# A change to a kernel

A Trainium2 kernel in Tile. Each change is traced through the code before it is run; then its result is given, and at the end why.

## The inputs

From the reference program:

~~~python
D_MODEL = 1024
BATCH = 1
SEQ = 1024
DEPTH = 2
CHUNK = 64
Q_BLOCK = 128
ROPE_THETA = 500000.0
NORM_EPS = 1e-6
N_MIXERS = 2
DA_HEADS = 8
DA_HEAD_DIM = D_MODEL // (2 * DA_HEADS)
DA_ROT = DA_HEAD_DIM // 4
MLA_HEADS = 16
MLA_Q_RANK = 384
MLA_KV_RANK = 256
MLA_NOPE = 64
MLA_ROPE = 32
MLA_V = 64
FFN_HIDDEN = 2816
CONV_WIDTH = 3
N_DA_LAYERS = (DEPTH + N_MIXERS - 1) // N_MIXERS
N_MLA_LAYERS = DEPTH // N_MIXERS
kernel_name = "hybrid_diffattn_mla_convffn"
_drawn_inputs = setup_inputs
def setup_inputs(seed: int = 0) -> dict:
    key = jax.random.key(seed)
    ks = jax.random.split(key, 24)
    f32 = jnp.float32
    def nrm(k, shape, scale):
        return jax.random.normal(k, shape, f32) * scale
    def gain(k, shape):
        return 1.0 + 0.01 * jax.random.normal(k, shape, f32)
    mla_in = MLA_Q_RANK + MLA_KV_RANK + MLA_ROPE
    return {
        "x": jax.random.normal(ks[0], (BATCH, SEQ, D_MODEL), f32),
        "attn_norm_g": gain(ks[1], (DEPTH, D_MODEL)),
        "ffn_norm_g": gain(ks[2], (DEPTH, D_MODEL)),
        "da_w_qkv": nrm(ks[3], (N_DA_LAYERS, D_MODEL, 3 * D_MODEL), D_MODEL ** -0.5),
        "da_lam_q1": nrm(ks[4], (N_DA_LAYERS, DA_HEAD_DIM), 0.1),
        "da_lam_k1": nrm(ks[5], (N_DA_LAYERS, DA_HEAD_DIM), 0.1),
        "da_lam_q2": nrm(ks[6], (N_DA_LAYERS, DA_HEAD_DIM), 0.1),
        "da_lam_k2": nrm(ks[7], (N_DA_LAYERS, DA_HEAD_DIM), 0.1),
        "da_subln_g": gain(ks[8], (N_DA_LAYERS, 2 * DA_HEAD_DIM)),
        "da_w_o": nrm(ks[9], (N_DA_LAYERS, D_MODEL, D_MODEL), D_MODEL ** -0.5),
        "mla_w_in": nrm(ks[10], (N_MLA_LAYERS, D_MODEL, mla_in), D_MODEL ** -0.5),
        "mla_q_norm_g": gain(ks[11], (N_MLA_LAYERS, MLA_Q_RANK)),
        "mla_kv_norm_g": gain(ks[12], (N_MLA_LAYERS, MLA_KV_RANK)),
        "mla_w_uq": nrm(ks[13], (N_MLA_LAYERS, MLA_Q_RANK, MLA_HEADS * (MLA_NOPE + MLA_ROPE)), MLA_Q_RANK ** -0.5),
        "mla_w_ukv": nrm(ks[14], (N_MLA_LAYERS, MLA_KV_RANK, MLA_HEADS * (MLA_NOPE + MLA_V)), MLA_KV_RANK ** -0.5),
        "mla_w_o": nrm(ks[15], (N_MLA_LAYERS, MLA_HEADS * MLA_V, D_MODEL), (MLA_HEADS * MLA_V) ** -0.5),
        "ffn_w_up": nrm(ks[16], (DEPTH, D_MODEL, 2 * FFN_HIDDEN), D_MODEL ** -0.5),
        "ffn_conv_w": nrm(ks[17], (DEPTH, CONV_WIDTH, 2 * FFN_HIDDEN), CONV_WIDTH ** -0.5),
        "ffn_conv_b": nrm(ks[18], (DEPTH, 2 * FFN_HIDDEN), 0.01),
        "ffn_w_down": nrm(ks[19], (DEPTH, FFN_HIDDEN, D_MODEL), FFN_HIDDEN ** -0.5),
        "final_norm_g": gain(ks[20], (D_MODEL,)),
    }
def setup_inputs(seed=0):
    import zlib
    import numpy as np
    out = dict(_drawn_inputs(seed))
    spreads = {}
    factors = {'attn_norm_g': 3.952,
     'ffn_norm_g': 6.366,
     'da_subln_g': 7.177,
     'mla_q_norm_g': 8.0,
     'mla_kv_norm_g': 21.677,
     'ffn_conv_b': 6.612,
     'final_norm_g': 34.883}
    for name, (base, spread) in spreads.items():
        noise = np.random.default_rng([zlib.crc32(name.encode()), seed]).standard_normal(out[name].shape)
        drawn = base * np.exp(spread * noise) if base else spread * noise
        out[name] = __import__('jax').numpy.asarray(drawn.astype(out[name].dtype))
    for name, factor in factors.items():
        out[name] = (out[name] * factor).astype(out[name].dtype)
    return out
~~~

## The kernel

This version passes the check below. Parts that the changes do not touch are left out, as marked.

~~~python
from contextlib import ExitStack
from types import SimpleNamespace
import numpy as np
import concourse.bass as bass
import concourse.tile as tile
from concourse import mybir
from concourse.masks import make_identity
F32 = mybir.dt.float32
F32R = mybir.dt.float32r
AF = mybir.ActivationFunctionType
ALU = mybir.AluOpType
AX = mybir.AxisListType
PSUM = bass.MemoryType.PSUM
DRAM = bass.MemoryType.DRAM
P = 128
S = 1024
D = 1024
NT = S // P
KD = D // P
EPS = 1e-6
NEG = -3.0e38
DA_HEADS = 8
DA_ROT = 16
LAMBDA_INIT = 0.8 - 0.6 * float(np.exp(-0.3 * 0))
MLA_HEADS = 16
Q_RANK = 384
KV_RANK = 256
MLA_ROPE = 32
MLA_SCALE = (64 + 32) ** -0.5
FFN = 2816
NF = FFN // P
def blocks(n, step=512):
    return [(a, min(step, n - a)) for a in range(0, n, step)]
class Ring:
    def __init__(self, k, *places):
        self.k, self.places, self.n = k, places, 0
    def __call__(self, shape, dt=F32):
        place = self.places[self.n % len(self.places)]
        self.n += 1
        return self.k.at(place, shape, dt)
class Trunk:
    def __init__(self, tc, ctx, a):
        self.tc, self.nc, self.ctx, self.a = tc, tc.nc, ctx, a
        pool = lambda name, **kw: ctx.enter_context(tc.tile_pool(name=name, bufs=1, **kw))
        self.const = pool("const")
        self.sm = pool("sm")
        self.mem = pool("mem")
        self.ps = pool("ps", space=PSUM)
        self.dr = pool("dr", space=DRAM)
        self.n = 0
        for kind, count, size in (("s", 14, 2048), ("u", 16, 1024), ("h", 12, 512)):
            for i in range(count):
                self.at(f"{kind}{i}", [P, size])
    def name(self, s):
        self.n += 1
        return f"{s}_{self.n}"
    def t(self, pool, tag, shape, bufs, dt=F32):
        return pool.tile(shape, dt, tag=tag, bufs=bufs, name=self.name(tag))
    def at(self, place, shape, dt=F32):
        if isinstance(place, str):
            return self.t(self.mem, place, shape, 1, dt)
        size = int(np.prod(shape[1:]))
        piece = place[: shape[0], :size]
        if dt != F32:
            piece = piece.bitcast(dt)
        if len(shape) == 3:
            piece = piece.rearrange("p (a b) -> p a b", b=shape[2])
        return piece
    def ring(self, *places):
        return Ring(self, *places)
    def cut(self, place, size=1024):
        tile = self.at(place, [P, 2048])
        return [tile[:, i : i + size] for i in range(0, 2048, size)]
    def stat(self, w=1):
        return self.t(self.sm, f"st{w}", [P, w], 16)
    def big(self):
        return self.t(self.ps, "S", [P, 1024], 2)
    def bank(self, tag="b"):
        return self.t(self.ps, tag, [P, 512], 1 if tag == "u" else 3)
    def mm3(self, out, lh, ll, rh, rl, first, last):
        mm = self.nc.tensor.matmul
        mm(out, lh, rl, start=first, stop=False)
        mm(out, lh, rh, start=False, stop=False)
        mm(out, ll, rh, start=False, stop=last)
    def hi(self, out, src, eng=None):
        if eng is self.nc.vector:
            eng.tensor_copy(out, src)
        else:
            self.nc.scalar.copy(out, src)
    def lo(self, out, src, hi, eng=None):
        (eng or self.nc.vector).tensor_sub(out, src, hi.bitcast(F32))
    def fetch(self, src, w):
        raw = self.raw([P, w])
        self.nc.sync.dma_start(raw, src)
        return raw
    def split(self, place, raw, eng=None):
        w = self.at(place, [P, 2, raw.shape[-1]], F32R)
        self.hi(w[:, 0, :], raw)
        self.lo(w[:, 1, :], raw, w[:, 0, :], eng or self.nc.gpsimd)
        return w[:, 0, :], w[:, 1, :]
    def scale(self, x, s, eng):
        if eng == "A":
            self.nc.scalar.mul(x, x, s)
        else:
            self.nc.gpsimd.tensor_mul(x, x, s.to_broadcast(list(x.shape)))
    def rstd(self, x, junk, n):
        nc = self.nc
        s, r = self.stat(), self.stat()
        nc.scalar.activation(junk, x, AF.Square, accum_out=s)
        nc.vector.tensor_scalar(s, s, 1.0 / n, EPS, ALU.mult, ALU.add)
        nc.gpsimd.tensor_tensor(r, s, self.mhalf, ALU.pow)
        return r
    def rsqrt(self, ring, r, x, scale):
        nc = self.nc
        v, t = ring([P, 512]), ring([P, 512])
        nc.scalar.activation(v, x, AF.Identity, bias=self.eps, scale=scale)
        nc.scalar.activation(t, v, AF.Ln)
        nc.scalar.activation(r, t, AF.Exp, scale=-0.5)
        nc.gpsimd.tensor_mul(t, r, r)
        nc.vector.scalar_tensor_tensor(t, t, -0.5, v, ALU.mult, ALU.mult)
        nc.vector.scalar_tensor_tensor(r, t, 1.5, r, ALU.add, ALU.mult)
    def turn_blocks(self, src, dst):
        n = src.shape[-1] // P
        ps = self.bank()
        for k in range(n):
            self.nc.tensor.transpose(ps[:, k * P : (k + 1) * P], src[:, k * P : (k + 1) * P], self.ident)
        v = ps[:, : n * P].rearrange("p (k s) -> p k s", s=P)
        self.hi(dst(0), v)
        self.lo(dst(1), v, dst(0))
    def gain(self, place, src):
        g = self.at(place, [P, src.shape[-1]])
        self.nc.sync.dma_start(g, src.partition_broadcast(P))
        return g
    def constants(self):
        nc, a = self.nc, self.a
        c = lambda name, shape, dt=F32: self.const.tile(shape, dt, name=name, tag=name)
# ... lines 137 to 164 left out
    def rope(self, ring, acc, cos, sin, half_rot, rows=P):
        nc = self.nc
        r, sw = ring([P, 512]), ring([P, 512])
        swap = [i + half_rot if i < half_rot else i - half_rot if i < 2 * half_rot else i for i in range(32)]
        nc.scalar.copy(r[:rows], acc[:rows])
        nc.vector.stream_shuffle(sw[:rows], acc[:rows], swap)
        nc.gpsimd.tensor_mul(r[:rows], r[:rows], cos[:rows])
        nc.gpsimd.tensor_mul(sw[:rows], sw[:rows], sin[:rows])
        nc.gpsimd.tensor_add(r[:rows], r[:rows], sw[:rows])
        return r
    def turn(self, ring, p, probs):
        out = []
        for g in range(p + 1):
            ps = self.bank()
            which = [(0, 0), (0, 1), (1, 0), (1, 1)] if g < p else [(0, 0), (0, 1), (1, 1)]
            for j, (kb, t) in enumerate(which):
                k = (2 * g + kb) * P
                self.nc.tensor.transpose(ps[:, j * P : (j + 1) * P], probs[t][:, k : k + P], self.ident)
            m = len(which) * P
            x = ring([P, 2, 512], F32R)
            h, l = x[:, 0, :], x[:, 1, :]
            self.hi(h[:, :m], ps[:, :m])
            self.lo(l[:, :m], ps[:, :m], h[:, :m])
            out.append((h, l))
        return out
    @staticmethod
    def key_blocks(p, pt):
        for kb in range(2 * p + 2):
            last = kb == 2 * p + 1
            w = P if last else 2 * P
            yield kb, [x[:, (kb % 2) * 256 : (kb % 2) * 256 + w] for x in pt[kb // 2]], 2 * P - w
    @staticmethod
    def run(gen, n=None):
        while gen and (n is None or n > 0):
            try:
                next(gen[0])
            except StopIteration:
                gen.pop(0)
                continue
            if n is not None:
                n -= 1
    def steps(self, attend, units, prepare, n):
        steps = []
        for t in range(n + 2):
# ... lines 209 to 229 left out
    def diff_attention(self, o_d, prefetch):
        nc, a = self.nc, self.a
        H = [[[self.at(f"s{4 * half + 2 * part + g}", [P, 4, 512], F32R) for g in range(2)] for half in range(2)] for part in range(2)]
        tab = self.at("s12", [P, 2, S])
        self.raw = self.ring(*self.cut("s13"))
        self.w = self.ring("s8", "s9", "s10", "s11")
        R = SimpleNamespace(
            k=self.ring("u0", "u1", "u2"), qh=self.ring("u3", "u4"), v=self.ring("u5", "u6", "u7"),
            P=self.ring("u8", "u9", "u10", "u11", "u12"), pT=self.ring("u13", "u14", "u15"),
# ... lines 239 to 242 left out
        raws = {}
        def fetch_w(h, which):
            if h < DA_HEADS:
                raws[h, which] = self.fetch(a["da_wqkv"][h, which], D)
        def split_w(h, which):
            if h < DA_HEADS:
                raw = raws.pop((h, which))
                w = self.w([P, 2, D], F32R)
                self.hi(w[:, 0, :], raw)
                self.lo(w[:, 1, :], raw, w[:, 0, :], nc.gpsimd)
                heads[h]["w", which] = w[:, 0, :], w[:, 1, :]
        def fetch_x(i):
            x = R.P([P, D])
            nc.sync.dma_start(x, a["x"][i * P : (i + 1) * P, :])
            return x
        def token_tile(i, x):
            r = self.rstd(x, self.big(), D)
            nc.vector.scalar_tensor_tensor(x, x, r, g, ALU.mult, ALU.mult)
            s = slice((i % 4) * P, (i % 4 + 1) * P)
            for kg in range(2):
                self.turn_blocks(x[:, kg * 512 : (kg + 1) * 512], lambda part: H[part][i // 4][kg][:, :, s])
        def unit(h, which, half):
            hd = heads[h]
            return self.da_unit(R, H, hd["w", which], which, half, hd, tab)
        xs = [fetch_x(0)]
        g = self.gain("s11", a["attn_norm_g"][0])
        xs += [fetch_x(1), fetch_x(2)]
        fetch_w(0, 1)
# ... lines 271 to 284 left out
        self.run([unit(0, 0, 0)])
        for i in range(4, NT):
            if i + 3 < NT:
                xs += [fetch_x(i + 3)]
            token_tile(i, xs[i])
        self.run([unit(0, 2, 0)])
        def prepare(t):
            h, p = divmod(t, 4)
            if p == 0:
                split_w(h + 1, 1)
                fetch_w(h + 1, 0)
            if p == 1:
                split_w(h + 1, 0)
                fetch_w(h + 1, 2)
            if p == 2:
                split_w(h + 1, 2)
            if p == 3:
                fetch_w(h + 2, 1)
            if h + 1 == DA_HEADS:
                prefetch()
        def units(t):
            h, p = divmod(t, 4)
            todo = [[(h, 1, 1), (h, 2, 1)], [(h, 0, 1), (h + 1, 1, 0)], [(h + 1, 0, 0)], [(h + 1, 2, 0)]][p]
            return [unit(*u) for u in todo if u[0] < DA_HEADS]
        self.steps(lambda t: DaStep(self, R, *divmod(t, 4), heads, o_d), units, prepare, 4 * DA_HEADS)
    def da_unit(self, R, H, W, which, half, hd, tab):
        nc = self.nc
        acc = self.bank("u")
        for k in range(KD):
# ... lines 314 to 316 left out
            if k == 3:
                yield
        if which == 2:
            v = R.rope([P, 512])
            nc.scalar.copy(v, acc)
            yield
            hd["v"][half] = x = R.v([P, 2, 512], F32R)
            self.turn_blocks(v, lambda part: x[:, part, :].rearrange("p (k s) -> p k s", s=P))
            return
        s = slice(half * 512, (half + 1) * 512)
        r = self.rope(R.rope, acc, tab[:, 0, s], tab[:, 1, s], DA_ROT // 2)
        lo, up = slice(0, 64), slice(64, 128)
        if which == 1:
            hd["k"][half] = k = R.k([P, 2, 512], F32R)
            scale = 64 ** -0.5
            for c, own, other in ((0, lo, up), (1, up, lo)):
                nc.scalar.mul(k[own, c, :], r[own], scale)
                nc.vector.scalar_tensor_tensor(k[other, c, :], r[own], scale, k[own, c, :].bitcast(F32), ALU.mult, ALU.subtract)
        else:
            qh, ql = hd["q"][half] = R.qh([P, 2, 512], F32R), R.ql([P, 512], F32R)
            for c, own, other in ((0, lo, up), (1, up, lo)):
                self.hi(qh[own, c], r[own])
                self.hi(qh[other, c], r[own], nc.vector)
                self.lo(ql[own], r[own], qh[own, c], nc.gpsimd)
    PAIRS = [(q, q + 4) for q in range(4)]
    def project(self, i, ks, W, o_d, os, raw):
        nc = self.nc
        s = slice(i * P, (i + 1) * P)
        o = raw([P, 4, P])
        nc.sync.dma_start(o, o_d[ks[0] : ks[0] + 4, :, s].rearrange("k p s -> p k s"))
        oh, ol = (os([P, 4, P], F32R) for _ in range(2))
        self.hi(oh, o)
        self.lo(ol, o, oh, nc.gpsimd)
        def into(y, b):
            for j, k in enumerate(ks):
                self.mm3(y, oh[:, j, :], ol[:, j, :], W[k][0][:, b : b + 512], W[k][1][:, b : b + 512], j == 0, j == 3)
        return into
    def project_first(self, W, o_d, os, x_src, at, early):
        nc = self.nc
        X = [None] * NT
        for q, pair in enumerate(self.PAIRS):
            for i in pair:
                X[i] = at(q, i)
                nc.sync.dma_start(X[i], x_src[i * P : (i + 1) * P, :])
                into = self.project(i, range(0, 4), W, o_d, os, self.raw)
                if q < early:
                    for b in (0, 512):
                        y = self.bank("u")
                        into(y, b)
                        nc.vector.tensor_add(X[i][:, b : b + 512], X[i][:, b : b + 512], y)
                else:
                    y = self.big()
                    for b in (0, 512):
                        into(y[:, b : b + 512], b)
                    nc.vector.tensor_add(X[i], X[i], y)
        return X
    def project_rest(self, W, o_d, os, X, at, x_d, g, junk, places, nat, more):
        nc = self.nc
        T = {}
        sums = {}
        def operand(name, q):
            if name not in T:
                T[name] = [self.at(place, [P, 4, 512], F32R) for place in places[name]]
            a, b = (X[i] for i in self.PAIRS[q])
            first, rest = slice(0, 512), slice(512, 1024)
            if name in ("B11", "B21", "B22"):
                src = {"B11": a[:, first], "B21": a[:, rest], "B22": b[:, rest]}[name]
            elif name == "T1":
                src = sums[q] = nat([P, 512])
                nc.gpsimd.tensor_sub(src, b[:, first], a[:, first])
            elif name == "T2":
                src = sums[q]
                nc.vector.tensor_sub(src, b[:, rest], src)
            elif name == "T4":
                src = sums[q]
                nc.vector.tensor_sub(src, a[:, rest], src)
            else:
                src = more([P, 512])
                nc.gpsimd.tensor_sub(src, b[:, rest], b[:, first])
            s = slice(q * P, (q + 1) * P)
            self.turn_blocks(src, lambda part: T[name][part][:, :, s])
        def add(i):
            into = self.project(i, range(4, 8), W, o_d, os, self.raw)
            y = self.big()
            for b in (0, 512):
                into(y[:, b : b + 512], b)
            x, X[i] = X[i], at(i, X[i])
            nc.vector.tensor_add(X[i], x, y)
            nc.sync.dma_start(x_d[i * P : (i + 1) * P, :], X[i])
            return self.rstd(X[i], junk, D)
        def norm(i, r):
            nc.vector.scalar_tensor_tensor(X[i], X[i], r, g, ALU.mult, ALU.mult)
        def second(q, r):
            norm(q + 4, r)
            operand("B22", q)
            operand("T1", q)
            if q < 3:
                operand("T3", q)
        r = None
        for q in range(4):
            r0 = add(q)
            if q:
                second(q - 1, r)
            r = add(q + 4)
            norm(q, r0)
            operand("B11", q)
            operand("B21", q)
        def more_of(*which):
            return lambda: [operand(*x) for x in which]
        return T, [
            lambda: second(3, r), more_of(("T2", 0), ("T2", 1), ("T2", 2)), more_of(("T2", 3), ("T3", 3), ("T4", 0)),
            more_of(("T4", 1), ("T4", 2)), more_of(("T4", 3)),
        ]
    ORDER = [("A11", "B11"), ("S2", "T2"), ("S1", "T1"), ("S3", "T3"), ("A12", "B21"), ("A22", "T4"), ("S4", "B22")]
    ORDER0 = [("A11", "B11"), ("A12", "B21"), ("S1", "T1"), ("S4", "B22"), ("S2", "T2"), ("S3", "T3"), ("A22", "T4")]
    def up(self, layer, T, pl, g_d, late):
        nc, a = self.nc, self.a
        ring, sums = self.ring(*pl.w), self.ring(*pl.sums)
        order = lambda n: (self.ORDER if n >= 7 else self.ORDER0)[n % 7]
        W, raws, made = {}, {}, {}
        made_ready = []
        def prepare(n):
            f = n // 7
            made_ready.append(n)
            if f >= NF:
                return
            if n % 7 == 0:
                raws[f] = [self.fetch(a["ffn_up"][layer, half * NF + f], D) for half in range(2)]
            (gate, val), first, rest = raws[f], slice(0, 512), slice(512, 1024)
            def sum_of(name):
                if (f, name) not in made:
                    x, y, op = {
                        "S1": lambda: (val[:, first], val[:, rest], ALU.add),
                        "S2": lambda: (sum_of("S1"), gate[:, first], ALU.subtract),
                        "S3": lambda: (gate[:, first], val[:, first], ALU.subtract),
                        "S4": lambda: (gate[:, rest], sum_of("S2"), ALU.subtract),
                    }[name]()
                    made[f, name] = sums([P, 512])
                    nc.vector.tensor_tensor(made[f, name], x, y, op)
                return made[f, name]
            name = order(n)[0]
            src = {"A11": gate[:, first], "A12": gate[:, rest], "A22": val[:, rest]}.get(name)
            if src is None:
                src = sum_of(name)
            W[n] = w = ring([P, 2, 512], F32R)
            self.hi(w[:, 0, :], src)
            self.lo(w[:, 1, :], src, w[:, 0, :], nc.gpsimd)
        AHEAD = len(pl.w) - 1
        for n in range(2):
            prepare(n)
        first, rest = slice(0, 512), slice(512, 1024)
        for f in range(NF):
            one, two = self.big(), self.big()
            bank = dict(S1=one[:, first], S3=one[:, rest], A22=two[:, first], S4=two[:, rest])
            u = [self.at(place, [P, S]) for place in pl.u]
            gate, val = u
            add = nc.vector.tensor_add
            for j in range(7):
                n = 7 * f + j
                name, t = order(n)
                w = W.pop(n)
                out = bank.get(name)
                if out is None:
                    out = self.bank()
                for k in range(4):
                    wh, wl = (w[:, part, k * P : (k + 1) * P] for part in range(2))
                    rh, rl = (T[t][part][:, k, :] for part in range(2))
                    self.mm3(out, wh, wl, rh, rl, k == 0, k == 3)
                if name == "A11":
                    nc.scalar.copy(val[:, first], out)
                elif name == "S2":
                    add(gate[:, rest], out, val[:, first])
                elif name == "S3":
                    add(val[:, rest], out, gate[:, rest])
                    add(gate[:, rest], bank["S1"], gate[:, rest])
                elif name == "A12":
                    add(gate[:, first], out, val[:, first])
                elif name == "A22":
                    add(val[:, first], out, val[:, rest])
                    add(val[:, rest], bank["S1"], val[:, rest])
                if j == 6:
                    add(gate[:, rest], bank["S4"], gate[:, rest])
                if late:
                    late.pop(0)()
                upto = n + AHEAD if not late else n + 3
                while len(made_ready) <= upto:
                    prepare(len(made_ready))
            t = [self.at(place, [P, S]) for place in pl.t]
            for half in (1, 0):
                cv = self.conv[layer][:, half * NF + f, :]
                nc.scalar.activation(t[half], u[half], AF.Identity, bias=cv[:, 3:4], scale=cv[:, 2:3])
                nc.vector.scalar_tensor_tensor(t[half][:, 1:], u[half][:, : S - 1], cv[:, 1:2], t[half][:, 1:], ALU.mult, ALU.add)
                nc.vector.scalar_tensor_tensor(t[half][:, 2:], u[half][:, : S - 2], cv[:, 0:1], t[half][:, 2:], ALU.mult, ALU.add)
            nc.scalar.activation(t[0], t[0], AF.Silu)
            nc.vector.tensor_mul(t[0], t[0], t[1])
            nc.scalar.dma_start(g_d[f], t[0])
    def down(self, layer, pl, g_d, x_d, done, ahead):
        nc, a = self.nc, self.a
        ring = self.ring(*pl.down)
        self.raw = self.ring(*pl.first_raw)
        X = []
        bounds = np.cumsum([0] + pl.groups)
        ops = {}
        def load(n):
            ops[n] = []
            for f in range(bounds[n], bounds[n + 1]):
                pair = []
                for src in (g_d[f], a["ffn_down"][layer, f * P : (f + 1) * P, :]):
                    raw = self.fetch(src, D)
                    w = ring([P, 2, D], F32R)
                    self.hi(w[:, 0, :], raw)
                    self.lo(w[:, 1, :], raw, w[:, 0, :], nc.gpsimd)
                    pair.append(w)
                ops[n].append(pair)
        load(0)
        for i in range(NT):
            X.append(self.at(pl.X[i], [P, D]))
            nc.sync.dma_start(X[i], x_d[i * P : (i + 1) * P, :])
        late = []
        for n, size in enumerate(pl.groups):
            if n == 1:
                self.raw = self.ring(*pl.down_raw)
            if n + 1 < len(pl.groups):
                load(n + 1)
            for i in range(NT):
                s = slice(i * P, (i + 1) * P)
                y = self.big()
                for j, (g, w) in enumerate(ops[n]):
                    for b in (slice(0, 512), slice(512, 1024)):
                        self.mm3(y[:, b], g[:, 0, s], g[:, 1, s], w[:, 0, b], w[:, 1, b], j == 0, j == size - 1)
                nc.vector.tensor_add(X[i], X[i], y)
                if n + 1 == len(pl.groups):
                    late.append(done(i, X[i]))
                    if i >= 2:
                        late.pop(0)()
            ahead(n)
        for d in late:
            d()
    PACKS = [[("q", j), ("kv", 2 * j), ("kv", 2 * j + 1)] for j in range(4)] + [[("q", 4), ("q", 5)], [("q", 6)], [("q", 7)]]
    def mla_input(self, W, hts, v_d):
        nc, a = self.nc, self.a
        where = {}
        for (wh, wl), blocks_of in zip(W, self.PACKS):
            off = 0
            for kind, k in blocks_of:
                m = 384 if kind == "q" else 288
                where[kind, k] = wh[:, off : off + m], wl[:, off : off + m]
                off += m
        g = self.gain("u7", a["mla_g"])
        places = iter(["u0", "u1", "u2", "u3", "u12", "u13", "u8", "u9"])
        cq, cq2, ckv = [[], []], [[], []], [[], []]
        for half in range(2):
            for part in range(2):
                cq[part].append(self.at(next(places), [P, 2, 512], F32R))
                ckv[part].append(self.at(next(places), [P, 2, 512], F32R))
                cq2[part].append(self.at(f"h{2 * half + part}", [P, 512], F32R))
        cT = SimpleNamespace(q=lambda part, half, k: cq2[part][half] if k == 2 else cq[part][half][:, k, :],
                             kv=lambda part, half, k: ckv[part][half][:, k, :])
        kp = [self.at(f"h{4 + half}", [MLA_ROPE, 512]) for half in range(2)]
        rope, nats = self.ring("h6", "h7"), self.ring("u10", "u11")
        late = SimpleNamespace()
        def latents(i):
            acc = self.big()
            for k in range(KD):
                for b, m, kind in ((0, 384, "q"), (512, 288, "kv")):
                    wh, wl = where[kind, k]
                    self.mm3(acc[:, b : b + m], hts[i][:, 0, k, :], hts[i][:, 1, k, :], wh, wl, k == 0, k == KD - 1)
            nat = nats([P, 672])
            for b, m, off in ((0, 384, 0), (512, 256, 384)):
                d = nat[:, off : off + m]
                r = self.rstd(acc[:, b : b + m], d, m)
                nc.vector.scalar_tensor_tensor(d, acc[:, b : b + m], r, g[:, off : off + m], ALU.mult, ALU.mult)
            nc.scalar.copy(nat[:, 640:672], acc[:, 768:800])
            return nat
        def turn(i, nat):
            half = i // 4
            s = slice((i % 4) * P, (i % 4 + 1) * P)
            ps = self.bank()
            for j in range(3):
                nc.tensor.transpose(ps[:, j * P : (j + 1) * P], nat[:, j * P : (j + 1) * P], self.ident)
            v = ps.rearrange("p (k s) -> p k s", s=P)
            for dst, src in ((cq, v[:, 0:2]), (cq2, v[:, 2])):
                h, l = (x[half][:, s] if dst is cq2 else x[half][:, :, s] for x in dst)
                self.hi(h, src)
                self.lo(l, src, h)
            ps = self.bank()
            for j in range(2):
                nc.tensor.transpose(ps[:, j * P : (j + 1) * P], nat[:, (3 + j) * P : (4 + j) * P], self.ident)
            nc.tensor.transpose(ps[:MLA_ROPE, 256:384], nat[:, 640:672], self.ident)
            v = ps[:, :256].rearrange("p (k s) -> p k s", s=P)
            self.hi(ckv[0][half][:, :, s], v)
            self.lo(ckv[1][half][:, :, s], v, ckv[0][half][:, :, s])
            nc.scalar.copy(kp[half][:, s], ps[:MLA_ROPE, 256:384])
        def values(i):
            half = i // 4
            s = slice((i % 4) * P, (i % 4 + 1) * P)
            y = self.big()
            for b in (0, 512):
                for k in range(2):
                    ch, cl = (cT.kv(part, half, k)[:, s] for part in range(2))
                    self.mm3(y[:, b : b + 512], ch, cl, late.wv[k][0][:, b : b + 512], late.wv[k][1][:, b : b + 512], k == 0, k == 1)
            vs = self.raw([P, D])
            nc.scalar.copy(vs, y)
            nc.sync.dma_start(v_d[:, :, i].rearrange("h p e -> p h e"), vs.rearrange("p (h e) -> p h e", e=P))
        def rotary(half):
            s = slice(half * 512, (half + 1) * 512)
            r = self.rope(rope, kp[half], late.tab[:, 0, s], late.tab[:, 1, s], MLA_ROPE // 2, MLA_ROPE)
            t = nats([MLA_ROPE, 2, 512], F32R)
            self.hi(t[:, 0, :], r[:MLA_ROPE])
            self.lo(t[:, 1, :], r[:MLA_ROPE], t[:, 0, :], nc.gpsimd)
            for j, k in enumerate(late.kT):
                for r0 in (64, 96):
                    self.hi(k[r0 : r0 + 32, :, s], t, nc.vector if j % 2 else None)
        nat = {}
# ... lines 631 to 646 left out
    def mla_heads(self, cT, kT, v_d, o_d, prefetch):
# ... lines 648 to 650 left out
        W, V, raws = {}, {}, {}
# ... lines 652 to 655 left out
        R = SimpleNamespace(P=self.ring("u4", "u5", "u6", "u7", *more), pT=self.ring("u10", "u11", *spare), o=self.ring("h4", "h5"))
        def fetch_w(p):
            raws["w"] = self.fetch(a["mla_w"][p], D)
        def split_w(p):
            raw = raws["w"]
            w = w_ring([P, 2, D], F32R)
            self.hi(w[:, 0, :], raw)
            self.lo(w[:, 1, :], raw, w[:, 0, :], nc.gpsimd)
            W[p] = w[:, 0, :], w[:, 1, :]
        def fetch_v(p):
            raws["v"] = self.fetch(v_d[p].rearrange("p k e -> p (k e)"), D)
        def split_v(p):
            rv = raws["v"].rearrange("p (k h e) -> p k h e", h=2, e=64)
            V[p] = v = v_ring([P, NT, 2, 2, 64], F32R)
            self.hi(v[:, :, :, 0, :], rv)
            self.lo(v[:, :, :, 1, :], rv, v[:, :, :, 0, :], nc.gpsimd)
# ... lines 672 to 686 left out
        def k_unit(p, half):
            acc = self.bank()
            for k in range(2):
                wh, wl = (w[:, 768 + k * P : 768 + (k + 1) * P] for w in W[p])
                self.mm3(acc, wh, wl, cT.kv(0, half, k), cT.kv(1, half, k), k == 0, k == 1)
            yield
            s = slice(half * 512, (half + 1) * 512)
            for j in range(2):
                k = heads[2 * p + j]["k"] = kT[(2 * p + j) % 4]
                src = acc[j * 64 : j * 64 + 64]
                self.hi(k[0:64, 0, s], src)
                self.lo(k[0:64, 1, s], src, k[0:64, 0, s])
        def pair_units(p):
            return [
                lambda: k_unit(p, 0), lambda: k_unit(p, 1),
                lambda: q_unit(2 * p, 0), lambda: q_unit(2 * p, 1),
                lambda: q_unit(2 * p + 1, 0), lambda: q_unit(2 * p + 1, 1),
            ]
# ... lines 705 to 711 left out
        def prepare(t):
            p, u = divmod(t, 8)
            for at, ahead, f in ((2, 1, fetch_v), (4, 1, split_v), (5, 2, fetch_w), (7, 2, split_w)):
                if u == at and p + ahead < pairs:
                    f(p + ahead)
            if p + 1 == pairs:
                prefetch()
        def units(t):
            p, u = divmod(t, 8)
            if p + 1 == pairs or u > 5:
                return []
            return [pair_units(p + 1)[u]()]
        self.steps(lambda t: MlaStep(self, R, *divmod(t, 4), heads, V, o_d), units, prepare, 4 * MLA_HEADS)
class Step:
    def __init__(self, k, R, h, p, heads):
        self.k, self.R, self.h, self.p, self.hd, self.heads = k, R, h, p, heads[h], heads
        self.l, self.probs = [], []
    def turn(self):
        self.pt = self.k.turn(self.R.pT, self.p, self.probs)
class DaStep(Step):
    def __init__(self, k, R, h, p, heads, o_d):
        super().__init__(k, R, h, p, heads)
        self.dst = o_d[h, :, (p // 2) * 512 : (p // 2 + 1) * 512]
# ... lines 735 to 771 left out
    def weigh(self, j):
        k, nc, l = self.k, self.k.nc, self.l[j]
        p0, p1 = self.probs[j]
        w = k.stat()
        nc.vector.reciprocal(l, l)
        nc.vector.tensor_mul(w, l[:, 1:2], k.neglam)
        k.scale(p0, l[:, 0:1], "P" if self.p < 2 else "A")
        nc.vector.scalar_tensor_tensor(p0, p1, w, p0, ALU.mult, ALU.add)
        self.probs[j] = p0
    def product(self):
        k, nc, p = self.k, self.k.nc, self.p
        cols = slice((p % 2) * 256, (p % 2 + 1) * 256)
        if p % 2 == 0:
            self.hd["o"] = self.R.o([P, 512])
# ... lines 786 to 791 left out
        if p % 2 == 1:
            sq, self.sh, self.sl = (self.R.fin([P, 512], dt) for dt in (F32, F32R, F32R))
            nc.scalar.activation(sq, self.o, AF.Square)
            k.hi(self.sh, sq, nc.vector)
            k.lo(self.sl, sq, self.sh, nc.gpsimd)
    def finish(self):
        k, nc = self.k, self.k.nc
        if self.p % 2 == 0:
            return
        ss = k.bank()
        nc.tensor.matmul(ss, k.ones, self.sl, start=True, stop=False)
        nc.tensor.matmul(ss, k.ones, self.sh, start=False, stop=True)
        r = self.R.fin([P, 512])
        k.rsqrt(self.R.fin, r, ss, 1.0 / P)
        nc.vector.scalar_tensor_tensor(r, self.o, k.g_sub, r, ALU.mult, ALU.mult)
        nc.sync.dma_start(self.dst, r)
class MlaStep(Step):
    def __init__(self, k, R, h, p, heads, V, o_d):
        super().__init__(k, R, h, p, heads)
        self.V = V
        self.dst = o_d[h // 2, (h % 2) * 64 : (h % 2) * 64 + 64, (p // 2) * 512 : (p // 2 + 1) * 512]
    def scores(self, j):
        k, nc = self.k, self.k.nc
        i = 2 * self.p + j
        n = (i + 1) * P
        q, kt = self.hd["q"], self.hd["k"]
        qs = slice(i * P, (i + 1) * P)
        nm, l = k.stat(), k.stat()
        if j == 0 or n > 512:
            self.ps, self.e = k.big(), self.R.P([P, S])
        sc, e = (x[:, :n] if n > 512 else x[:, j * 512 : j * 512 + n] for x in (self.ps, self.e))
        for b, m in blocks(n):
            k.mm3(sc[:, b : b + m], q[:, 0, qs], q[:, 1, qs], kt[:, 0, b : b + m], kt[:, 1, b : b + m], True, True)
# ... lines 825 to 829 left out
    def weigh(self, j):
        nc, l, e = self.k.nc, self.l[j], self.probs[j]
        nc.vector.reciprocal(l, l)
        self.k.scale(e, l[:, 0:1], "P")
    def product(self):
        k, nc, h, p = self.k, self.k.nc, self.h, self.p
        cols = slice((p % 2) * 256, (p % 2 + 1) * 256)
        if p % 2 == 0:
            self.hd["o"] = self.R.o([64, 512])
# ... lines 839 to 848 left out
    def finish(self):
        pass
def kernel_body(tc, a, out):
    with ExitStack() as ctx:
# ... lines 853 to 855 left out
        dram = lambda name, shape: k.dr.tile(shape, F32, name=name)
        o_d = [dram(f"o_d{l}", [KD, P, S]) for l in range(2)]
        v_d = dram("v_d", [KD, P, NT, P])
        x_d = [dram(f"x_d{l}", [S, D]) for l in range(3)]
        g_d = [dram(f"g_d{l}", [NF, P, S]) for l in range(2)]
        units = lambda *ids: [f"u{i}" for i in ids]
        slots = lambda *ids: [f"s{i}" for i in ids]
        halves = lambda *ids: [f"h{i}" for i in ids]
        def prefetcher(w_o, W, places):
            raws = []
            def step():
                while raws:
                    W.append(k.split(places[len(W)], raws.pop(0), nc.vector if len(W) % 2 else None))
                while len(W) + len(raws) < KD and len(raws) < 2:
                    i = len(W) + len(raws)
                    raws.append(k.fetch(w_o[i * P : (i + 1) * P, :], D))
            def finish():
                while raws or len(W) < KD:
                    step()
            return step, finish
        W = []
        step, finish = prefetcher(a["da_w_o"], W, slots(*range(8)))
        k.diff_attention(o_d[0], step)
        finish()
        first = {}
        def at(q, i):
            if i == q:
                first[q] = k.cut(f"s{8 + q}")
            return first[q][i // 4]
        X = k.project_first(W, o_d[0], k.ring(*k.cut("s12", 512)), a["x"], at, 2)
        k.raw = k.ring("u14", "u15")
        pl = SimpleNamespace(
            T=dict(B11=slots(0, 1), B21=slots(2, 3), B22=slots(12, 13), T1=slots(8, 9), T2=slots(10, 11), T3=slots(4, 5), T4=slots(6, 7)),
            w=units(12, 13, 8, 9, 10, 11, 0, 1, 2, 3), sums=halves(9, 10, 11, 4, 5, 6, 7, 8), u=units(4, 5), t=units(6, 7),
            down=slots(0, 1, 10, 11, 8, 9, 4, 5, 2, 3, 6, 7, 12, 13), down_raw=units(14, 15, 5, 6, 7),
            X=units(0, 1, 2, 3, 12, 13, 8, 9), first_raw=units(14, 15, 10, 11), groups=[2, 3, 3, 3, 3, 3, 3, 2],
        )
        T, late = k.project_rest(
            W, o_d[0], k.ring(*halves(0, 1, 2, 3)), X, lambda i, x: k.at(f"u{i}", [P, D]), x_d[0],
            k.gain("u10", a["ffn_norm_g"][0]), k.at("u11", [P, D]), pl.T, k.ring(*halves(4, 5, 6, 7)), k.ring("h8"))
        k.up(0, T, pl, g_d[0], late)
        W_in, hts = [], []
        xn_ring = k.ring("u10", "u11")
        ht_ring = k.ring(*slots(4, 5, 2, 3, 6, 7, 12, 0))
        in_places = slots(10, 11, 8, 9)
        g = [None]
        def ahead(n):
            if n == 0:
                g[0] = k.gain("u4", a["attn_norm_g"][1])
            left = len(pl.groups) - 1 - n
            if left == 2:
                for j in range(4):
                    W_in.append(k.split(in_places[j], k.fetch(a["mla_w_in"][j], 960), nc.vector if j % 2 else None))
            if left == 1:
                k.raw = k.ring("u14", "u15")
                raw = k.fetch(a["mla_w_in"][4][:, :768], 768)
                W_in.append([k.at(place, [P, 768], F32R) for place in ("u5", "u6")])
                k.hi(W_in[4][0], raw)
                k.lo(W_in[4][1], raw, W_in[4][0], nc.gpsimd)
                raw = k.fetch(a["mla_w_in"][5][:, :768], 768)
                for j in range(2):
                    W_in.append([k.at(f"h{8 + 2 * j + part}", [P, 384], F32R) for part in range(2)])
                    k.hi(W_in[-1][0], raw[:, j * 384 : (j + 1) * 384])
                    k.lo(W_in[-1][1], raw[:, j * 384 : (j + 1) * 384], W_in[-1][0])
        def done(i, x):
            nc.sync.dma_start(x_d[1][i * P : (i + 1) * P, :], x)
            xn = xn_ring([P, D])
            r = k.rstd(x, xn, D)
            nc.gpsimd.tensor_mul(xn, x, g[0])
            nc.scalar.mul(xn, xn, r)
            def turn():
                ht = ht_ring([P, 2, KD, P], F32R)
                hts.append(ht)
                for k0 in (0, 4):
                    k.turn_blocks(xn[:, k0 * P : (k0 + 4) * P], lambda part: ht[:, part, k0 : k0 + 4, :])
            return turn
        k.down(0, pl, g_d[0], x_d[0], done, ahead)
        k.raw = k.ring("u14", "u15")
        cT, kT = k.mla_input(W_in, hts, v_d)
        W = []
        step, finish = prefetcher(a["mla_w_o"], W, slots(10, 11, 3, 6, 1, 13, 0, 7))
        k.mla_heads(cT, kT, v_d, o_d[1], step)
        finish()
        places = iter(units(0, 1, 2, 3, 12, 13, 8, 9))
        X = k.project_first(W, o_d[1], k.ring(*halves(0, 1, 2, 3)), x_d[1], lambda q, i: k.at(next(places), [P, D]), 1)
        pl = SimpleNamespace(
            T=dict(B11=slots(8, 9), B21=slots(12, 4), B22=slots(2, 5), T1=slots(10, 11), T2=slots(3, 6), T3=slots(1, 13), T4=slots(0, 7)),
            w=units(6, 7, 10, 11, 4, 5, 8, 9, 0, 1), sums=halves(9, 10, 11, 4, 5, 6, 7, 8), u=units(2, 3), t=units(12, 13),
            down=slots(8, 9, 3, 6, 10, 11, 1, 13, 12, 4, 0, 7, 2, 5), down_raw=units(14, 15, 3, 12, 13),
            X=units(8, 9, 0, 1, 6, 7, 10, 11), first_raw=units(14, 15, 4, 5), groups=[2, 3, 3, 3, 3, 3, 2, 3],
        )
        T, late = k.project_rest(
            W, o_d[1], k.ring(*halves(0, 1, 2, 3)), X, lambda i, x: x, x_d[2],
            k.gain("u4", a["ffn_norm_g"][1]), k.at("u5", [P, D]), pl.T, k.ring(*halves(4, 5, 6, 7)), k.ring("h8"))
        k.up(1, T, pl, g_d[1], late)
        y_ring = k.ring("u4", "u5")
        def ahead(n):
            if n == 0:
                g[0] = k.gain("u2", a["final_g"])
        def done(i, x):
            y = y_ring([P, D])
            r = k.rstd(x, y, D)
            nc.vector.scalar_tensor_tensor(y, x, r, g[0], ALU.mult, ALU.mult)
            nc.sync.dma_start(out[i * P : (i + 1) * P, :], y)
            return lambda: None
        k.down(1, pl, g_d[1], x_d[2], done, ahead)
def rope_table(rot):
    inv = np.float32(500000.0) ** (-np.arange(0, rot, 2, dtype=np.float32) / np.float32(rot))
    ang = np.arange(S, dtype=np.float32)[:, None] * inv[None, :].astype(np.float32)
    return np.cos(ang).astype(np.float32), np.sin(ang).astype(np.float32)
def layouts(x, attn_norm_g, ffn_norm_g, da_w_qkv, da_lam_q1, da_lam_k1, da_lam_q2, da_lam_k2,
            da_subln_g, da_w_o, mla_w_in, mla_q_norm_g, mla_kv_norm_g, mla_w_uq, mla_w_ukv,
            mla_w_o, ffn_w_up, ffn_conv_w, ffn_conv_b, ffn_w_down, final_norm_g):
    c = np.ascontiguousarray
    tok = lambda t: t.reshape(NT, P, -1)
    a = {"x": c(x[0]), "attn_norm_g": attn_norm_g, "ffn_norm_g": ffn_norm_g}
    w = da_w_qkv[0].reshape(KD, P, 3, DA_HEADS, P)
    a["da_wqkv"] = c(w.transpose(3, 2, 1, 0, 4).reshape(DA_HEADS, 3, P, D))
    a["lam"] = c(np.stack([da_lam_q1[0], da_lam_k1[0], da_lam_q2[0], da_lam_k2[0]]))
# ... lines 975 to 977 left out
    w = mla_w_in[0].reshape(KD, P, 672)
    block = {"q": lambda k: w[k, :, :384], "kv": lambda k: w[k, :, 384:]}
    packs = [np.concatenate([block[kind](k) for kind, k in pack], axis=-1) for pack in Trunk.PACKS[:4]]
    packs += [np.concatenate([block["q"](k) for k in pair], axis=-1) for pair in ((4, 5), (6, 7))]
    a["mla_w_in"] = c(np.stack([np.pad(x, ((0, 0), (0, 960 - x.shape[-1]))) for x in packs]))
    a["mla_w_o"] = c(mla_w_o[0])
# ... lines 984 to 990 left out
    a["mla_wuv"] = c(kv[..., 64:].reshape(KV_RANK, D))
    up = ffn_w_up.reshape(2, KD, P, 2 * NF, P)
    a["ffn_up"] = c(up.transpose(0, 3, 2, 1, 4).reshape(2, 2 * NF, P, D))
    a["ffn_down"] = ffn_w_down
    cv = np.concatenate([ffn_conv_w, ffn_conv_b[:, None, :]], axis=1).reshape(2, 4, 2 * NF, P)
    a["conv"] = c(cv.transpose(0, 3, 2, 1))
    a["final_g"] = final_norm_g
# ... lines 998 to 1002 left out
    a["rope_da"] = c(np.tile(tab, (1, 2, 1)).transpose(1, 0, 2))
# ... lines 1004 to 1008 left out
def kernel(**inputs):
# ... lines 1010 to 1013 left out
    for name, v in layouts(**{k: np.asarray(v) for k, v in inputs.items()}).items():
        arrays[f"in_{name}"] = v
        aps[name] = nc.dram_tensor(f"in_{name}", v.shape, mybir.dt.from_np(v.dtype), kind="ExternalInput").ap()
    out = nc.dram_tensor("out", (S, D), F32, kind="ExternalOutput").ap()
# ... lines 1018 to 1022 left out
~~~

## The check

Each version is built for the chip and then run in the instruction-level simulator with its race detector on. The run must end, and the outputs must be finite and agree with the reference within bounds. A version can fail by a data race, a semaphore race, a deadlock, NaN or inf, wrong values, a read of memory that it has not written, or a refusal by the build. The simulator fills memory that was never written with NaN and refuses most reads of bytes that still belong to an earlier tile. Tile gives a tile its slot at its first write; tiles of one tag take their slots in the order in which the code first writes them, while other ready work may be reordered; a deadlock over slots is found when the kernel is built.

## Change 1, to the kernel above

~~~diff
--- before.py
+++ after.py
@@ -374,62 +374,80 @@
         nc = self.nc
         T = {}
         sums = {}
-        def operand(name, q):
+        first, rest = slice(0, 512), slice(512, 1024)
+        def sub(name, q, eng):
+            a, b = (X[i] for i in self.PAIRS[q])
+            if name == "T1":
+                sums[q] = nat([P, 512])
+                eng.tensor_sub(sums[q], b[:, first], a[:, first])
+            elif name == "T2":
+                eng.tensor_sub(sums[q], b[:, rest], sums[q])
+            elif name == "T4":
+                eng.tensor_sub(sums[q], a[:, rest], sums[q])
+            else:
+                sums["T3", q] = more([P, 512])
+                eng.tensor_sub(sums["T3", q], b[:, rest], b[:, first])
+        def turn(name, q):
             if name not in T:
                 T[name] = [self.at(place, [P, 4, 512], F32R) for place in places[name]]
             a, b = (X[i] for i in self.PAIRS[q])
-            first, rest = slice(0, 512), slice(512, 1024)
-            if name in ("B11", "B21", "B22"):
-                src = {"B11": a[:, first], "B21": a[:, rest], "B22": b[:, rest]}[name]
-            elif name == "T1":
-                src = sums[q] = nat([P, 512])
-                nc.gpsimd.tensor_sub(src, b[:, first], a[:, first])
-            elif name == "T2":
+            src = {"B11": a[:, first], "B21": a[:, rest], "B22": b[:, rest], "T3": sums.get(("T3", q))}.get(name)
+            if src is None:
                 src = sums[q]
-                nc.vector.tensor_sub(src, b[:, rest], src)
-            elif name == "T4":
-                src = sums[q]
-                nc.vector.tensor_sub(src, a[:, rest], src)
-            else:
-                src = more([P, 512])
-                nc.gpsimd.tensor_sub(src, b[:, rest], b[:, first])
             s = slice(q * P, (q + 1) * P)
             self.turn_blocks(src, lambda part: T[name][part][:, :, s])
-        def add(i):
-            into = self.project(i, range(4, 8), W, o_d, os, self.raw)
-            y = self.big()
-            for b in (0, 512):
-                into(y[:, b : b + 512], b)
+        v, gp = nc.vector, nc.gpsimd
+        def norm(i):
+            nc.vector.scalar_tensor_tensor(X[i], X[i], r.pop(i), g, ALU.mult, ALU.mult)
+            if i >= 4:
+                sub("T1", i - 4, v if i == 7 else gp)
+        def turns(*which):
+            for x in which:
+                turn(*x)
+        def half(n):
+            if n < 2:
+                return
+            i = tiles[n - 2]
+            q = i % 4
+            if i < 4:
+                turns(("B11", q), ("B21", q))
+                if q:
+                    turns(("B22", q - 1))
+            else:
+                turns(("T1", q))
+                sub("T2", q, gp)
+                sub("T3", q, gp)
+        tiles = [i for pair in self.PAIRS for i in pair]
+        r = {}
+        ready = self.project(tiles[0], range(4, 8), W, o_d, os, self.raw)
+        region = self.tc.manual_schedule(engines={mybir.EngineType.PE, mybir.EngineType.DVE})
+        region.__enter__()
+        for n, i in enumerate(tiles):
+            into, y = ready, self.big()
+            into(y[:, :512], 0)
+            half(n)
+            if n + 1 < NT:
+                ready = self.project(tiles[n + 1], range(4, 8), W, o_d, os, self.raw)
+            into(y[:, 512:], 512)
             x, X[i] = X[i], at(i, X[i])
             nc.vector.tensor_add(X[i], x, y)
             nc.sync.dma_start(x_d[i * P : (i + 1) * P, :], X[i])
-            return self.rstd(X[i], junk, D)
-        def norm(i, r):
-            nc.vector.scalar_tensor_tensor(X[i], X[i], r, g, ALU.mult, ALU.mult)
-        def second(q, r):
-            norm(q + 4, r)
-            operand("B22", q)
-            operand("T1", q)
-            if q < 3:
-                operand("T3", q)
-        r = None
-        for q in range(4):
-            r0 = add(q)
-            if q:
-                second(q - 1, r)
-            r = add(q + 4)
-            norm(q, r0)
-            operand("B11", q)
-            operand("B21", q)
-        def more_of(*which):
-            return lambda: [operand(*x) for x in which]
-        return T, [
-            lambda: second(3, r), more_of(("T2", 0), ("T2", 1), ("T2", 2)), more_of(("T2", 3), ("T3", 3), ("T4", 0)),
-            more_of(("T4", 1), ("T4", 2)), more_of(("T4", 3)),
+            r[i] = self.rstd(X[i], junk, D)
+            if n >= 1:
+                norm(tiles[n - 1])
+        turns(("B11", 3), ("B21", 3))
+        late = [
+            (lambda: turns(("B22", 2)), lambda: norm(7)),
+            (lambda: turns(("T1", 3), ("B22", 3)), lambda: [sub("T2", 3, v), sub("T3", 3, gp)]),
+            (lambda: turns(("T2", 0), ("T2", 1), ("T2", 2)), lambda: [sub("T4", q, gp) for q in range(3)]),
+            (lambda: turns(("T2", 3), ("T3", 0), ("T3", 1)), lambda: sub("T4", 3, v)),
+            (lambda: turns(("T3", 2), ("T3", 3), ("T4", 0)), lambda: None),
+            (lambda: turns(("T4", 1), ("T4", 2), ("T4", 3)), lambda: None),
         ]
+        return T, late, region
     ORDER = [("A11", "B11"), ("S2", "T2"), ("S1", "T1"), ("S3", "T3"), ("A12", "B21"), ("A22", "T4"), ("S4", "B22")]
     ORDER0 = [("A11", "B11"), ("A12", "B21"), ("S1", "T1"), ("S4", "B22"), ("S2", "T2"), ("S3", "T3"), ("A22", "T4")]
-    def up(self, layer, T, pl, g_d, late):
+    def up(self, layer, T, pl, g_d, late, region):
         nc, a = self.nc, self.a
         ring, sums = self.ring(*pl.w), self.ring(*pl.sums)
         order = lambda n: (self.ORDER if n >= 7 else self.ORDER0)[n % 7]
@@ -482,6 +500,8 @@
                     wh, wl = (w[:, part, k * P : (k + 1) * P] for part in range(2))
                     rh, rl = (T[t][part][:, k, :] for part in range(2))
                     self.mm3(out, wh, wl, rh, rl, k == 0, k == 3)
+                now, then = late.pop(0) if late else (lambda: None, lambda: None)
+                now()
                 if name == "A11":
                     nc.scalar.copy(val[:, first], out)
                 elif name == "S2":
@@ -496,8 +516,9 @@
                     add(val[:, rest], bank["S1"], val[:, rest])
                 if j == 6:
                     add(gate[:, rest], bank["S4"], gate[:, rest])
-                if late:
-                    late.pop(0)()
+                then()
+                if n == 6:
+                    region.__exit__(None, None, None)
                 upto = n + AHEAD if not late else n + 3
                 while len(made_ready) <= upto:
                     prepare(len(made_ready))
@@ -885,15 +906,15 @@
         X = k.project_first(W, o_d[0], k.ring(*k.cut("s12", 512)), a["x"], at, 2)
         k.raw = k.ring("u14", "u15")
         pl = SimpleNamespace(
-            T=dict(B11=slots(0, 1), B21=slots(2, 3), B22=slots(12, 13), T1=slots(8, 9), T2=slots(10, 11), T3=slots(4, 5), T4=slots(6, 7)),
-            w=units(12, 13, 8, 9, 10, 11, 0, 1, 2, 3), sums=halves(9, 10, 11, 4, 5, 6, 7, 8), u=units(4, 5), t=units(6, 7),
+            T=dict(B11=slots(0, 1), B21=slots(2, 3), B22=slots(8, 9), T1=slots(12, 13), T2=slots(10, 11), T3=slots(4, 5), T4=slots(6, 7)),
+            w=units(12, 13, 10, 11, 0, 1, 2, 3, 4, 5), sums=halves(9, 10, 11, 4, 5, 6, 7, 8), u=units(8, 9), t=units(6, 7),
             down=slots(0, 1, 10, 11, 8, 9, 4, 5, 2, 3, 6, 7, 12, 13), down_raw=units(14, 15, 5, 6, 7),
             X=units(0, 1, 2, 3, 12, 13, 8, 9), first_raw=units(14, 15, 10, 11), groups=[2, 3, 3, 3, 3, 3, 3, 2],
         )
-        T, late = k.project_rest(
+        T, late, region = k.project_rest(
             W, o_d[0], k.ring(*halves(0, 1, 2, 3)), X, lambda i, x: k.at(f"u{i}", [P, D]), x_d[0],
-            k.gain("u10", a["ffn_norm_g"][0]), k.at("u11", [P, D]), pl.T, k.ring(*halves(4, 5, 6, 7)), k.ring("h8"))
-        k.up(0, T, pl, g_d[0], late)
+            k.gain("u10", a["ffn_norm_g"][0]), k.at("u11", [P, D]), pl.T, k.ring(*halves(4, 5, 6, 7)), k.ring(*halves(8, 0, 1, 2)))
+        k.up(0, T, pl, g_d[0], late, region)
         W_in, hts = [], []
         xn_ring = k.ring("u10", "u11")
         ht_ring = k.ring(*slots(4, 5, 2, 3, 6, 7, 12, 0))
@@ -940,14 +961,14 @@
         X = k.project_first(W, o_d[1], k.ring(*halves(0, 1, 2, 3)), x_d[1], lambda q, i: k.at(next(places), [P, D]), 1)
         pl = SimpleNamespace(
             T=dict(B11=slots(8, 9), B21=slots(12, 4), B22=slots(2, 5), T1=slots(10, 11), T2=slots(3, 6), T3=slots(1, 13), T4=slots(0, 7)),
-            w=units(6, 7, 10, 11, 4, 5, 8, 9, 0, 1), sums=halves(9, 10, 11, 4, 5, 6, 7, 8), u=units(2, 3), t=units(12, 13),
+            w=units(6, 7, 4, 5, 0, 1, 2, 3, 8, 9), sums=halves(9, 10, 11, 4, 5, 6, 7, 8), u=units(10, 11), t=units(12, 13),
             down=slots(8, 9, 3, 6, 10, 11, 1, 13, 12, 4, 0, 7, 2, 5), down_raw=units(14, 15, 3, 12, 13),
             X=units(8, 9, 0, 1, 6, 7, 10, 11), first_raw=units(14, 15, 4, 5), groups=[2, 3, 3, 3, 3, 3, 2, 3],
         )
-        T, late = k.project_rest(
+        T, late, region = k.project_rest(
             W, o_d[1], k.ring(*halves(0, 1, 2, 3)), X, lambda i, x: x, x_d[2],
-            k.gain("u4", a["ffn_norm_g"][1]), k.at("u5", [P, D]), pl.T, k.ring(*halves(4, 5, 6, 7)), k.ring("h8"))
-        k.up(1, T, pl, g_d[1], late)
+            k.gain("u4", a["ffn_norm_g"][1]), k.at("u5", [P, D]), pl.T, k.ring(*halves(4, 5, 6, 7)), k.ring(*halves(8, 0, 1, 2)))
+        k.up(1, T, pl, g_d[1], late, region)
         y_ring = k.ring("u4", "u5")
         def ahead(n):
             if n == 0:
~~~

### Trace

1. Hunks in the diff's order, without judgement.
- `project_rest`: `operand` becomes `sub` (subtractions into `nat` and `more` rings) and `turn` (transposes into `T[name]`). `add`/`second` become an eight-trip loop over `tiles`, with the next tile's `project` issued one trip early. A `manual_schedule` region covers PE and DVE. `late` becomes six (now, then) pairs.
- `up`: takes `region`, runs `now()` after the matmuls and `then()` after the adds, and leaves the region at `n == 6`.
- `kernel_body`, layer 0: B22 goes to s8, s9 and T1 to s12, s13; `w` and `u` get new u-places; `more` grows from `h8` to `halves(8, 0, 1, 2)`.
- `kernel_body`, layer 1: new `w` and `u`; the same `more` ring.

2. Loop by hand. PAIRS is (0,4), (1,5), (2,6), (3,7), so `tiles` is 0, 4, 1, 5, 2, 6, 3, 7. `half(n)` handles `tiles[n - 2]`: n=2 gives 0, n=3 gives 4, n=4 gives 1, n=5 gives 5, n=6 gives 2, n=7 gives 6. `norm(tiles[n - 1])` runs at the end of trip n, so tile `tiles[n - 2]` was normalised in trip n-1, before `half(n)` turns it. T1 of q is subtracted in `norm(q + 4)`, with `X[q]` already normalised one trip earlier. Every `sums[q]` therefore exists before `turn("T1", q)`. The data order closes.

3. Do the moved T places collide in layer 0? W[4..7] sit in s4 to s7, X pairs start in s8 to s11, and `project_first` used s12 for `os` and s13 for raw. B11 and B21 use s0 to s3, whose W[0..3] were last read in `project_first`. T1 first turns at n=3 into s12, s13, after `project_first` and after `k.raw = k.ring("u14", "u15")`. B22 first turns in `half(4)` into s8, s9; their old tiles hold X[0], X[4], X[1], X[5], last read by `tensor_add(X[i], x, y)` in trips 0 to 3. All of these come earlier in code, so the moved T1 and B22 slots are free in time.

4. Does a `w` slot take a live X? In layer 0, `prepare(2)` and `prepare(3)` take u10 and u11 at n=0 of `up`, after `then()` ran `norm(7)`, the last reader of `g`; `junk` in u11 is finished too. `prepare(4)` takes u0 at n=1, while `sub("T4", 0, gp)` reads X[0] at n=2. The new tile must wait for that GpSimd read. W[4] is not needed until the matmuls of n=4, and the read itself needs only the T2 turn of n=2. ACT and GpSimd are not in the region's `engines` set, so no printed line forces those writes ahead of the T4 subtraction. No cycle follows from this place.

5. PSUM: each trip takes one `big()`, released by its `tensor_add`; two buffers hold `y` of trip n and n+1. `turn_blocks` takes a `bank()` between the two halves of `into`, a different tag. In `up`, `one` and `two` take both `big` buffers after trip 7's add. Each `mm3` group starts with `j == 0` over its own 512-column bank, so splitting `into` around the transposes leaves the accumulation groups intact; the Trainium skill says `first_mm` clears only its own bank.

6. The `more` ring now shares h0, h1, h2 with `os`, which is `k.ring(*halves(0, 1, 2, 3))`. Is each shared tag free when the other ring asks? Number the `project` calls m=0 to 7. Call m takes `os` indices 2m and 2m+1:
- even m takes h0, h1;
- odd m takes h2, h3.
Call m=0 is before the loop; call n+1 is issued in trip n, after `half(n)`. So m=4 is traced at n=3, m=5 at n=4, m=6 at n=5 and m=7 at n=6.

`sub("T3", q, gp)` asks for `more([P, 512])`:
- q=0 in `half(3)`: h8.
- q=1 in `half(5)`: h0.
- q=2 in `half(7)`: h1.
- q=3 in `late`: h2.

7. Follow tag h0 from n=3. Its tiles, in code order of first write, are:
- `oh` of m=4, read by the matmuls of trip 4;
- the T3 difference of q=1, written in `half(5)`;
- `oh` of m=6, written by `self.hi(oh, o)` just after, still in trip 5.
The second tile's reader is `turn("T3", 1)`, found only in `late`: `turns(("T2", 3), ("T3", 0), ("T3", 1))`, the fourth pair, run at j=3 of `up`. The place is a string, so `at` returns `self.t(self.mem, place, shape, 1, dt)`: one buffer.

8. Could the third tile still get the slot? It needs the T3 tile released, which needs the transposes of `turn("T3", 1)`. In the region the PE order is as written, so those transposes stand behind `into` of trip 6, whose stationary operand is `oh` of m=6. That copy waits for h0. The cycle is: `oh` of m=6 waits for release of T3 q=1; the release waits for the `late` transpose; the transpose stands behind the matmuls of trip 6; those wait for `oh`.

9. Does another ordering break it? Suppose PE could run the transposes early. `turn("T3", 1)` reads only the T3 difference, but `turn_blocks` must copy into `T["T3"]` in s4, s5. Those slots hold W[4], W[5], read by `self.project(i, range(4, 8), ...)` in trips 6 and 7. The bank the transpose fills can be copied out only then, and `turn("T3", 0)` comes before it under the same limit. Swapping the two h0 tiles is excluded, since tiles of one tag are first written in code order. The old code had `k.ring("h8")` for T3, disjoint from h0 to h3, and so had no such edge.

10. Remaining places. T3 q=2 takes h1 in `half(7)`, after the last even project (m=6), whose `ol` is read in trip 6: that one closes. T3 q=3 takes h2 after m=7: closes. Layer 1 passes the same two rings and repeats the h0 cycle. The builder's handling of `manual_schedule` itself is not shown, but the cycle stands through the slots alone.

11. Weighing: the T, `w`, PSUM and data-order places close. The h0 conflict in trip 5 is certain, and it stops the schedule before any value is computed. The forecast is a deadlock over slots, found while the kernel is built.

Verdict before the run: it deadlocks (chance of passing: 3 in 100).

### Result

The version deadlocked.

~~~text
DeadlockException: Deadlock detected!
Tile u14_1150_5790 (needed by I-5791, InstDMACopy from kernel.py::94) is waiting for a slot of tag 'u14' of pool 'mem' (bufs=1); all of that tag's slots are held by u14_1125_5642.
Tile h0_1126_5644 (needed by I-5646, InstTensorCopy from kernel.py::89) is waiting for a slot of tag 'h0' of pool 'mem' (bufs=1); all of that tag's slots are held by h0_1124_5640.
Tile u15_1191_5995 (needed by I-5996, InstDMACopy from kernel.py::94) is waiting for a slot of tag 'u15' of pool 'mem' (bufs=1); all of that tag's slots are held by u15_1151_5792.
Tile u2_1183_5953 (needed by I-5954, InstTensorCopy from kernel.py::89) is waiting for a slot of tag 'u2' of pool 'mem' (bufs=1); all of that tag's slots are held by u2_1118_5608.
If the tiles on a line above must be live at the same time, raise bufs= for their tag or give some of them another tag.
  line 1039, in kernel: with tile.TileContext(nc, schedule_with_timeline_sim=True) as tc:
~~~

## Trying a fix

Steps 7 and 8 found it: h0_1126 is `oh` of m=6, refused while h0_1124, the T3 difference of q=1, holds h0. The message's u14, u15 and u2 lines are followers. T3 needs four places apart from `os`, `nat` and the early `sums`.

~~~diff
--- before.py
+++ after.py
@@ -908,5 +908,5 @@
         pl = SimpleNamespace(
             T=dict(B11=slots(0, 1), B21=slots(2, 3), B22=slots(8, 9), T1=slots(12, 13), T2=slots(10, 11), T3=slots(4, 5), T4=slots(6, 7)),
-            w=units(12, 13, 10, 11, 0, 1, 2, 3, 4, 5), sums=halves(9, 10, 11, 4, 5, 6, 7, 8), u=units(8, 9), t=units(6, 7),
+            w=units(12, 13, 10, 11, 0, 1, 2, 3, 4, 5), sums=halves(0, 1, 2, 3, 4, 5, 6, 7), u=units(8, 9), t=units(6, 7),
             down=slots(0, 1, 10, 11, 8, 9, 4, 5, 2, 3, 6, 7, 12, 13), down_raw=units(14, 15, 5, 6, 7),
             X=units(0, 1, 2, 3, 12, 13, 8, 9), first_raw=units(14, 15, 10, 11), groups=[2, 3, 3, 3, 3, 3, 3, 2],
@@ -914,5 +914,5 @@
         T, late, region = k.project_rest(
             W, o_d[0], k.ring(*halves(0, 1, 2, 3)), X, lambda i, x: k.at(f"u{i}", [P, D]), x_d[0],
-            k.gain("u10", a["ffn_norm_g"][0]), k.at("u11", [P, D]), pl.T, k.ring(*halves(4, 5, 6, 7)), k.ring(*halves(8, 0, 1, 2)))
+            k.gain("u10", a["ffn_norm_g"][0]), k.at("u11", [P, D]), pl.T, k.ring(*halves(4, 5, 6, 7)), k.ring(*halves(8, 9, 10, 11)))
         k.up(0, T, pl, g_d[0], late, region)
         W_in, hts = [], []
@@ -962,5 +962,5 @@
         pl = SimpleNamespace(
             T=dict(B11=slots(8, 9), B21=slots(12, 4), B22=slots(2, 5), T1=slots(10, 11), T2=slots(3, 6), T3=slots(1, 13), T4=slots(0, 7)),
-            w=units(6, 7, 4, 5, 0, 1, 2, 3, 8, 9), sums=halves(9, 10, 11, 4, 5, 6, 7, 8), u=units(10, 11), t=units(12, 13),
+            w=units(6, 7, 4, 5, 0, 1, 2, 3, 8, 9), sums=halves(0, 1, 2, 3, 4, 5, 6, 7), u=units(10, 11), t=units(12, 13),
             down=slots(8, 9, 3, 6, 10, 11, 1, 13, 12, 4, 0, 7, 2, 5), down_raw=units(14, 15, 3, 12, 13),
             X=units(8, 9, 0, 1, 6, 7, 10, 11), first_raw=units(14, 15, 4, 5), groups=[2, 3, 3, 3, 3, 3, 2, 3],
@@ -968,5 +968,5 @@
         T, late, region = k.project_rest(
             W, o_d[1], k.ring(*halves(0, 1, 2, 3)), X, lambda i, x: x, x_d[2],
-            k.gain("u4", a["ffn_norm_g"][1]), k.at("u5", [P, D]), pl.T, k.ring(*halves(4, 5, 6, 7)), k.ring(*halves(8, 0, 1, 2)))
+            k.gain("u4", a["ffn_norm_g"][1]), k.at("u5", [P, D]), pl.T, k.ring(*halves(4, 5, 6, 7)), k.ring(*halves(8, 9, 10, 11)))
         k.up(1, T, pl, g_d[1], late, region)
         y_ring = k.ring("u4", "u5")
~~~

T3 gets h8 to h11, disjoint from `os`. The first four `sums` take h0 to h3, whose `os` tiles end in trip 7; h4 to h7 are asked for at j=5, after the T4 turns. This also stops `prepare(5)` waiting at j=2, in fixed DVE order, for h4, held until j=4. Both rings keep their lengths and no space is added. Unprinted handling of the region remains the main risk. Chance of passing: 82 in 100.

The patched version passed the check.

The passing run agrees with the cause: with the T3 differences off the `os` tags, and `sums` moved with them, the deadlock is gone. The patched version was not run on a chip. It cures the fault for the check and keeps all of the change's order, giving up only its choice of places. "T3 needs four places apart" overstates: by step 10, q=2 on h1 and q=3 on h2 close. Writing the difference of q=1 only after the last `os` tile of its tag would also break the `h0` cycle. No run tested the `sums` hunks alone.

## Why change 1 failed

The deciding rule is Tile's: tiles of one tag are first written in code order, and with one buffer each waits for the release of the tile before it. The order of the banks of tag `b` closes the cycle without any assumption about the region: the bank of `turn("T3", 1)` comes after that of `turns(("T1", 3), ...)`, which needs `X[7]`, finished after trip 7, and the tag of `big()` places the first write of trip 7's `y` after that of trip 6's. In the original kernel `k.ring("h8")` shared no tag with `os`.

On a chip. The build stops while the instructions are being ordered, so no program exists and nothing reaches a chip.

The trace in hindsight. Step 7 decided the case: it listed the `h0` tiles in order and found the second one's reader in `late`. Steps 6 and 8 recount the places and the trips correctly. Step 8 takes the PE order from `manual_schedule`, whose handling no printed line shows; steps 9 and 10 lean on the slots instead.

The limit in step 9 does not close the cycle by itself: the T3 difference in `h0` is released by the transposes, not by the copy out of their bank, and tag `b` has three buffers.

The weighing did not look at `sums` against `nat`. At j=2 `prepare(5)` asks for `h4`, which holds the difference of q=0 until the T4 turn at j=4. If the region fixes the DVE order, that is a likely second cycle. The patched version removes it together with the first, so no run shows it alone. The layer 1 repeat was not run separately either.

To carry over. When a ring is widened onto tags that another ring still cycles through, list each shared tag's tiles in code order. Check that each tile's last reader does not depend on the next tile of that tag, above all when that reader has been deferred.
